# A change to a kernel

A Trainium2 kernel in Tile. Each change is traced through the code before it is run; then its result is given, and at the end why.

## The inputs

From the reference program:

~~~python
D_MODEL = 1024
BATCH = 1
SEQ = 256
DEPTH = 2
D_MIX = D_MODEL
HG_HEADS = 4
HG_DK = 128
HG_DV = 128
HG_W = HG_HEADS * HG_DV
HG_CHUNK = 64
NSA_HEADS = 8
NSA_KV_HEADS = 2
NSA_DH = 64
NSA_G = NSA_HEADS // NSA_KV_HEADS
NSA_W = NSA_HEADS * NSA_DH
KV_W = NSA_KV_HEADS * NSA_DH
CMP_BLOCK = 32
CMP_STRIDE = 16
CMP_HIDDEN = 128
SLC_BLOCK = 64
SLC_TOPK = 16
SLC_Q_BLOCK = 64
WINDOW = 512
Q_BLOCK = 128
FORCE_SCORE = 1e4
ROPE_THETA = 500000.0
ROPE_DIM = NSA_DH // 4
PLE_DIM = 256
RMS_EPS = 1e-6
IN_SPLITS = (HG_W,) * 5 + (NSA_W,) + (KV_W,) * 6 + (3 * NSA_HEADS, NSA_W)
IN_COLS = 5 * HG_W + NSA_W + 6 * KV_W + 3 * NSA_HEADS + NSA_W
kernel_name = "hymba_hgrn2_nsa_trunk"
_drawn_inputs = setup_inputs
def setup_inputs(seed: int = 0) -> dict:
    key = jax.random.key(seed)
    ks = jax.random.split(key, 16)
    n = jax.random.normal
    f32 = jnp.float32
    return {
        "x": n(ks[0], (BATCH, SEQ, D_MODEL), f32),
        "p": n(ks[1], (DEPTH, BATCH, SEQ, PLE_DIM), f32),
        "norm_g": 1.0 + 0.05 * n(ks[2], (DEPTH, D_MODEL), f32),
        "w_in": n(ks[3], (DEPTH, D_MODEL, IN_COLS), f32) * D_MODEL ** -0.5,
        "hgrn_lb": 0.5 * n(ks[4], (DEPTH, HG_HEADS * HG_DK), f32),
        "hgrn_onorm_g": 1.0 + 0.05 * n(ks[5], (DEPTH, HG_DV), f32),
        "nsa_qnorm_g": 1.0 + 0.05 * n(ks[6], (DEPTH, NSA_DH), f32),
        "nsa_knorm_g": 1.0 + 0.05 * n(ks[7], (DEPTH, 3, NSA_DH), f32),
        "cmp_pe": 0.1 * n(ks[8], (DEPTH, 2, CMP_BLOCK, NSA_DH), f32),
        "cmp_w1": n(ks[9], (DEPTH, 2, CMP_BLOCK * NSA_DH, CMP_HIDDEN), f32) * (CMP_BLOCK * NSA_DH) ** -0.5,
        "cmp_w2": n(ks[10], (DEPTH, 2, CMP_HIDDEN, NSA_DH), f32) * CMP_HIDDEN ** -0.5,
        "w_out": n(ks[11], (DEPTH, D_MIX, D_MODEL), f32) * (0.5 * D_MIX ** -0.5),
        "ple_norm_g": 1.0 + 0.05 * n(ks[12], (DEPTH, D_MODEL), f32),
        "w_pg": n(ks[13], (DEPTH, D_MODEL, D_MODEL), f32) * D_MODEL ** -0.5,
        "w_pp": n(ks[14], (DEPTH, PLE_DIM, D_MODEL), f32) * (0.5 * PLE_DIM ** -0.5),
    }
def setup_inputs(seed=0):
    import zlib
    import numpy as np
    out = dict(_drawn_inputs(seed))
    spreads = {}
    factors = {'norm_g': 3.066,
     'hgrn_onorm_g': 7.117,
     'nsa_qnorm_g': 8.0,
     'nsa_knorm_g': 8.0,
     'cmp_pe': 7.868,
     'ple_norm_g': 24.582}
    for name, (base, spread) in spreads.items():
        noise = np.random.default_rng([zlib.crc32(name.encode()), seed]).standard_normal(out[name].shape)
        drawn = base * np.exp(spread * noise) if base else spread * noise
        out[name] = __import__('jax').numpy.asarray(drawn.astype(out[name].dtype))
    for name, factor in factors.items():
        out[name] = (out[name] * factor).astype(out[name].dtype)
    return out
~~~

## The kernel

This version passes the check below.

~~~python
from contextlib import ExitStack
import numpy as np
import concourse.bass as bass
import concourse.tile as tile
from concourse import mybir
from concourse._compat import with_exitstack
F32 = mybir.dt.float32
F32R = mybir.dt.float32r
BF = mybir.dt.bfloat16
U8 = mybir.dt.uint8
AF = mybir.ActivationFunctionType
OP = mybir.AluOpType
AX = mybir.AxisListType
T, D, L = 256, 1024, 2
NK = D // 128
EPS = 1e-6
PAIRS = [(0, 4), (1, 5), (2, 6), (3, 7)]
HORD = [h for p in PAIRS for h in p]
LEV = [1, 2, 4, 8, 16, 32, 64]
SM_NG, SM_PG, SM_OG, SM_QG, SM_QR, SM_KC, SM_KR, SM_GQ, SM_GK, SM_PE, SM_N = \
    0, 8, 16, 17, 18, 19, 20, 22, 38, 70, 102
CN_ID, CN_CA, CN_CN, CN_CM, CN_RO, CN_VM, CN_BD, CN_KM, CN_N = \
    0, 128, 256, 496, 736, 768, 776, 904, 934
def in_groups():
    c = {}
    o = 0
    for n, w in (("hq", 512), ("hf", 512), ("hi", 512), ("hgo", 512), ("hz", 512), ("nq", 512),
                 ("kcm", 128), ("vcm", 128), ("ksl", 128), ("vsl", 128), ("kwn", 128),
                 ("vwn", 128), ("ng", 24), ("nz", 512)):
        c[n] = np.arange(o, o + w)
        o += w
    perm = np.concatenate([np.arange(h * 64, h * 64 + 64) for h in HORD])
    c["nq"] = c["nq"][perm]
    c["nz"] = c["nz"][perm]
    c["ng"] = c["ng"].reshape(3, 8)[:, HORD].reshape(-1)
    ch = []
    def two(n):
        ch.append((n + "0", c[n][:256]))
        ch.append((n + "1", c[n][256:]))
    two("hf")
    ch.append(("cm", np.concatenate([c["kcm"], c["vcm"]])))
    two("nq")
    ch.append(("kk", np.concatenate([c["ksl"], c["kwn"], c["ng"]])))
    ch.append(("vv", np.concatenate([c["vsl"], c["vwn"]])))
    two("hq")
    two("hi")
    two("nz")
    two("hz")
    two("hgo")
    return ch
CHUNKS = in_groups()
@with_exitstack
def trunk(ctx: ExitStack, tc: tile.TileContext, d):
    nc = tc.nc
    PE, V, S, G = nc.tensor, nc.vector, nc.scalar, nc.gpsimd
    cst = ctx.enter_context(tc.tile_pool(name="cst", bufs=1))
    wr = ctx.enter_context(tc.tile_pool(name="wr", bufs=3))
    wsp = ctx.enter_context(tc.tile_pool(name="wsp", bufs=2))
    act = ctx.enter_context(tc.tile_pool(name="act", bufs=1))
    tmp = ctx.enter_context(tc.tile_pool(name="tmp", bufs=2))
    ps = ctx.enter_context(tc.tile_pool(name="ps", bufs=1, space=bass.MemoryType.PSUM))
    def mmt(name="mm"):
        return ps.tile([128, 512], F32, name=name, tag="mm", bufs=3)
    def axt(name="ax"):
        return ps.tile([128, 512], F32, name=name, tag="ax", bufs=4)
    h = act.tile([128, NK, T], F32, name="h")
    for i in range(2):
        nc.sync.dma_start(out=h[:, 4 * i:4 * i + 4], in_=d["xT"][:, 4 * i:4 * i + 4])
    sm = []
    for l in range(L):
        s = cst.tile([128, SM_N], F32, name=f"sm{l}")
        sm.append(s)
    nc.sync.dma_start(out=sm[0], in_=d["sm"][0])
    cn = cst.tile([128, CN_N], F32, name="cn")
    hm = cst.tile([128, 8, 128], U8, name="hm")
    lbt = cst.tile([128, L, 4], F32, name="lbt")
    ones = cst.tile([128, 1], F32, name="ones")
    V.memset(ones, 1.0)
    mhalf = cst.tile([128, 16], F32, name="mhalf")
    V.memset(mhalf, -0.5)
    idf = cn[:, CN_ID:CN_ID + 128]
    idb = cst.tile([128, 128], BF, name="idb")
    cab = cst.tile([128, 128], BF, name="cab")
    cnb = cst.tile([128, 240], BF, name="cnb")
    lbv = cst.tile([128, 2, 4], F32, name="lbv")
    def late_consts():
        nc.sync.dma_start(out=cn, in_=d["cn"])
        hmf = wr.tile([128, 8, 128], F32, name="hmf", tag="raw")
        nc.sync.dma_start(out=hmf, in_=d["hm"])
        V.tensor_copy(hm, hmf)
        nc.sync.dma_start(out=lbt, in_=d["lb"])
        nc.sync.dma_start(out=sm[1], in_=d["sm"][1])
        V.tensor_copy(idb, idf)
        V.tensor_copy(cab, cn[:, CN_CA:CN_CA + 128])
        V.tensor_copy(cnb, cn[:, CN_CN:CN_CN + 240])
    AT = [cst.tile([128, 4, 128], F32, name=f"at{i}") for i in range(2)]
    for a in AT:
        G.memset(a, 0.0)
    nload = [0]
    def load(src, n, k=NK):
        raw = wr.tile([128, k * n], F32, name="raw", tag="raw")
        nc.sync.dma_start(out=raw, in_=src)
        return raw.rearrange("p (k n) -> p k n", k=k)
    def split(raw, n, k=NK):
        hi = wsp.tile([128, k, n], F32R, name="hi", tag="hi")
        lo = wsp.tile([128, k, n], F32R, name="lo", tag="lo")
        for a in range(0, k, 4):
            b = min(a + 4, k)
            i = nload[0]
            nload[0] += 1
            if i % 2 == 0:
                G.tensor_scalar(hi[:, a:b], raw[:, a:b], 1.0, 1.0, op0=OP.mult, op1=OP.mult)
            else:
                S.activation(hi[:, a:b], raw[:, a:b], AF.Copy)
            V.tensor_tensor(lo[:, a:b], raw[:, a:b], hi[:, a:b].bitcast(F32), op=OP.subtract)
        return hi, lo
    def xsplit(name):
        xh = act.tile([128, NK, T], F32R, name=name + "h", tag="xh", bufs=2)
        xl = act.tile([128, NK, T], F32R, name=name + "l", tag="xl", bufs=2)
        return xh, xl
    def scaled_split(x, src, g, k):
        S.activation(x[0][:, k], src, AF.Copy, scale=g)
        V.scalar_tensor_tensor(x[1][:, k], src, g, x[0][:, k].bitcast(F32), op0=OP.mult,
                               op1=OP.subtract)
    def proj_b(w, x, n=256):
        p = mmt()
        for j in range(n // 128):
            o = p[:, j * 256:(j + 1) * 256]
            c = slice(j * 128, (j + 1) * 128)
            for k in range(NK):
                PE.matmul(o, lhsT=w[0][:, k, c], rhs=x[0][:, k], start=k == 0, stop=False)
                PE.matmul(o, lhsT=w[0][:, k, c], rhs=x[1][:, k], start=False, stop=False)
                PE.matmul(o, lhsT=w[1][:, k, c], rhs=x[0][:, k], start=False, stop=k == NK - 1)
        return p.rearrange("p (j t) -> p j t", j=2)
    def proj_a(w, x, n, out, tt):
        c = slice(tt * 128, (tt + 1) * 128)
        for k in range(NK):
            PE.matmul(out, lhsT=x[0][:, k, c], rhs=w[0][:, k], start=k == 0, stop=False)
            PE.matmul(out, lhsT=x[0][:, k, c], rhs=w[1][:, k], start=False, stop=False)
            PE.matmul(out, lhsT=x[1][:, k, c], rhs=w[0][:, k], start=False, stop=k == NK - 1)
    def sq_acc(acc, src, k):
        t = tmp.tile([128, T], F32, name="sq")
        if k == 0:
            S.activation(acc, src, AF.Square)
        else:
            S.activation(t, src, AF.Square)
            G.tensor_tensor(acc, acc, t, op=OP.add)
    def row_stats(acc):
        p = axt("st")
        for tt in range(2):
            PE.matmul(p[:, tt:tt + 1], lhsT=acc[:, tt * 128:(tt + 1) * 128], rhs=ones,
                      start=True, stop=True)
        ve = tmp.tile([128, 2], F32, name="ve")
        V.tensor_scalar(ve, p[:, 0:2], 1.0 / D, EPS, op0=OP.mult, op1=OP.add)
        r = tmp.tile([128, 2], F32, name="r")
        G.tensor_tensor(r, ve, mhalf[:, 0:2], op=OP.pow)
        q = axt("rb")
        for tt in range(2):
            PE.matmul(q[:, tt * 128:(tt + 1) * 128], lhsT=r[:, tt:tt + 1].to_broadcast([128, 128]),
                      rhs=idf, start=True, stop=True)
        R = tmp.tile([128, T], F32, name="R")
        S.activation(R, q[:, 0:T], AF.Copy)
        return ve, r, R
    x = xsplit("xa")
    acc = tmp.tile([128, T], F32, name="acc")
    for k in range(NK):
        scaled_split(x, h[:, k], sm[0][:, SM_NG + k:SM_NG + k + 1], k)
        sq_acc(acc, h[:, k], k)
    for l in range(L):
        sml = sm[l]
        def scol(c, n=1):
            return sml[:, c:c + n]
        off = [0]
        wch = {}
        for name, cols in CHUNKS:
            wch[name] = (off[0], len(cols))
            off[0] += len(cols) * NK
        def chunk(name):
            o, n = wch[name]
            return split(load(d["w_in"][l, :, o:o + NK * n], n), n)
        w = chunk("hf0")
        if l == 0:
            late_consts()
        ve, r, R = row_stats(acc)
        Rb = R[:, None, :].to_broadcast([128, 2, T])
        e64 = tmp.tile([128, 2], F32, name="e64")
        V.tensor_scalar(e64, ve, EPS * 64.0, None, op0=OP.mult)
        e1 = tmp.tile([128, 2], F32, name="e1")
        V.tensor_scalar(e1, ve, EPS, None, op0=OP.mult)
        rh = tmp.tile([128, 2], F32, name="rh")
        V.tensor_scalar(rh, r, 0.5, None, op0=OP.mult)
        if l > 0:
            dl = tmp.tile([128, 4], F32, name="dl")
            V.tensor_tensor(dl, lbt[:, l], lbt[:, l - 1], op=OP.subtract)
            S.activation(lbv[:, 0], dl, AF.Sigmoid)
            S.activation(lbv[:, 1], dl, AF.Sigmoid, scale=-1.0)
        FG = act.tile([128, 4, T], F32, name="FG", tag="tF")
        KG = act.tile([128, 4, T], F32, name="KG", tag="tG")
        for c in range(2):
            if c:
                w = chunk("hf1")
            p = proj_b(w, x)
            fl = tmp.tile([128, 2, T], F32, name="fl", tag="t512", bufs=3)
            V.tensor_tensor(fl, p, Rb, op=OP.mult)
            hs = slice(2 * c, 2 * c + 2)
            S.activation(FG[:, hs], fl, AF.Sigmoid)
            S.activation(KG[:, hs], fl, AF.Sigmoid, scale=-1.0)
            if l > 0:
                for hd in range(2 * c, 2 * c + 2):
                    V.tensor_scalar(FG[:, hd], FG[:, hd], lbv[:, 1, hd:hd + 1], lbv[:, 0, hd:hd + 1],
                                    op0=OP.mult, op1=OP.add)
                    V.tensor_scalar(KG[:, hd], KG[:, hd], lbv[:, 1, hd:hd + 1], None, op0=OP.mult)
        w = chunk("cm")
        w1 = [load(d["w1"][l, :, v * 2048:(v + 1) * 2048], 128, 16) for v in range(2)]
        w2 = tmp.tile([128, 2, 64], F32, name="w2")
        nc.sync.dma_start(out=w2, in_=d["w2"][l])
        p = proj_b(w, x)
        XS = act.tile([128, 2, 2, T], F32, name="XS", tag="tQ")
        for g in range(2):
            gp = slice(64 * g, 64 * g + 64)
            V.tensor_tensor(XS[0:64, :, g, :], p[gp], R[gp, None, :].to_broadcast([64, 2, T]),
                            op=OP.mult)
            V.tensor_tensor(XS[64:128, :, g, 0:T - 1], p[gp, :, 1:T],
                            R[gp, None, 1:T].to_broadcast([64, 2, T - 1]), op=OP.mult)
        BL = act.tile([128, 2, 16, 2, 15], F32, name="BL", tag="tK")
        for v in range(2):
            for g in range(2):
                src = XS[:, v, g, 0:240].rearrange("p (c j two) -> p j c two", j=8, two=2)
                src2 = XS[:, v, g, 16:256].rearrange("p (c j two) -> p j c two", j=8, two=2)
                pe = scol(SM_PE + 16 * v, 16)
                V.tensor_tensor(BL[:, v, 0:8, g, :], src[:, :, :, 0],
                                pe[:, 0:8, None].to_broadcast([128, 8, 15]), op=OP.add)
                V.tensor_tensor(BL[:, v, 8:16, g, :], src2[:, :, :, 0],
                                pe[:, 8:16, None].to_broadcast([128, 8, 15]), op=OP.add)
        ph = axt("hid")
        hid = tmp.tile([128, 2, 30], F32, name="hid")
        hvr = tmp.tile([128, 4, 30], F32, name="hvr")
        for v in range(2):
            o = ph[:, v * 32:v * 32 + 30]
            for j in range(16):
                PE.matmul(o, lhsT=w1[v][:, j], rhs=BL[:, v, j].rearrange("p g c -> p (g c)"),
                          start=j == 0, stop=j == 15)
            S.activation(hid[:, v], o, AF.Tanh, scale=0.5)
        V.scalar_tensor_tensor(hvr, hid[:, 1, None, :].to_broadcast([128, 4, 30]), 1.0,
                               ph[:, None, 32:62].to_broadcast([128, 4, 30]), op0=OP.add, op1=OP.mult)
        hk = tmp.tile([128, 2, 15], F32, name="hk")
        V.scalar_tensor_tensor(hk.rearrange("p g c -> p (g c)"), hid[:, 0], 1.0, ph[:, 0:30],
                               op0=OP.add, op1=OP.mult)
        pk = axt("kc")
        for g in range(2):
            PE.matmul(pk[64 * g:64 * g + 64, 0:15], lhsT=w2[:, 0], rhs=hk[:, g], start=True, stop=True)
        PE.matmul(pk[0:120, 64:128], lhsT=hvr.rearrange("p a b -> p (a b)"), rhs=w2[:, 1],
                  start=True, stop=True)
        VCB = act.tile([128, 8, 64], F32, name="VCB")
        V.tensor_tensor(VCB[0:120], pk[0:120, None, 64:128].to_broadcast([120, 8, 64]),
                        cn[0:120, CN_VM:CN_VM + 8, None].to_broadcast([120, 8, 64]), op=OP.mult)
        kcr = tmp.tile([128, 15], F32, name="kcr")
        S.activation(kcr, pk[:, 0:15], AF.Copy, scale=0.5)
        kcs = tmp.tile([128, 15], F32, name="kcs")
        V.tensor_tensor(kcs, kcr, kcr, op=OP.mult)
        pk2 = axt("kc2")
        PE.matmul(pk2[:, 0:15], lhsT=cn[:, CN_BD:CN_BD + 128], rhs=kcs, start=True, stop=True)
        kcv = tmp.tile([128, 15], F32, name="kcv")
        V.tensor_scalar(kcv, pk2[:, 0:15], 1.0 / 64, EPS, op0=OP.mult, op1=OP.add)
        kci = tmp.tile([128, 15], F32, name="kci")
        G.tensor_tensor(kci, kcv, mhalf[:, 0:15], op=OP.pow)
        kcn = tmp.tile([128, 15], F32, name="kcn")
        V.scalar_tensor_tensor(kcn, kcr, scol(SM_KC), kci, op0=OP.mult, op1=OP.mult)
        KCB = tmp.tile([128, 2, 15], F32, name="KCB")
        V.tensor_tensor(KCB, kcn[:, None, :].to_broadcast([128, 2, 15]),
                        cn[:, CN_KM:CN_KM + 30].rearrange("p (g c) -> p g c", g=2), op=OP.mult)
        rt = cn[:, CN_RO:CN_RO + 32].rearrange("p (t x i) -> p t x i", t=2, x=2)
        rope = {}
        for nm, c0 in (("q", SM_GQ), ("k0", SM_GK), ("k1", SM_GK + 16)):
            t = tmp.tile([128, 2, 2, 2, 8], F32, name="rp" + nm)
            for x2 in range(2):
                V.tensor_tensor(t[:, :, x2], rt[:, :, x2, None, :].to_broadcast([128, 2, 2, 8]),
                                scol(c0, 16).rearrange("p (a i) -> p a i", a=2)[:, None]
                                .to_broadcast([128, 2, 2, 8]), op=OP.mult)
            rope[nm] = t
        def do_rope(xt, tab, tt, nh):
            v = xt[:, :, 0:16].rearrange("p h (a i) -> p h a i", a=2)
            ta = tmp.tile([128, nh, 2, 8], F32, name="ra", tag="ra")
            tb = tmp.tile([128, nh, 2, 8], F32, name="rb2", tag="rb2")
            V.tensor_tensor(ta, v, tab[:, tt, 0, None].to_broadcast([128, nh, 2, 8]), op=OP.mult)
            V.tensor_tensor(tb, v, tab[:, tt, 1, None].to_broadcast([128, nh, 2, 8]), op=OP.mult)
            V.tensor_tensor(v[:, :, 0], ta[:, :, 0], tb[:, :, 1], op=OP.subtract)
            V.tensor_tensor(v[:, :, 1], ta[:, :, 1], tb[:, :, 0], op=OP.add)
        qN = act.tile([128, 4, T], F32, name="qN", tag="tq0")
        qR = act.tile([128, 4, T], F32, name="qR", tag="tq1")
        for c in range(2):
            w = chunk(f"nq{c}")
            p = mmt()
            for tt in range(2):
                proj_a(w, x, 256, p[:, tt * 256:(tt + 1) * 256], tt)
            sq = tmp.tile([128, 512], F32, name="sqq", tag="t512", bufs=3)
            S.activation(sq, p, AF.Square)
            ss = tmp.tile([128, 2, 4], F32, name="ss")
            V.tensor_reduce(ss, sq.rearrange("p (t h e) -> p t h e", t=2, h=4), axis=AX.X, op=OP.add)
            vv = tmp.tile([128, 2, 4], F32, name="vv")
            V.tensor_tensor(vv, ss, e64[:, :, None].to_broadcast([128, 2, 4]), op=OP.add)
            rq = tmp.tile([128, 8], F32, name="rq")
            G.tensor_tensor(rq, vv.rearrange("p t h -> p (t h)"), mhalf[:, 0:8], op=OP.pow)
            qn = tmp.tile([128, 8, 64], F32, name="qn", tag="t512", bufs=3)
            V.tensor_tensor(qn, p.rearrange("p (h e) -> p h e", e=64),
                            rq[:, :, None].to_broadcast([128, 8, 64]), op=OP.mult)
            for which in range(2):
                if which:
                    for tt in range(2):
                        do_rope(qn[:, 4 * tt:4 * tt + 4], rope["q"], tt, 4)
                pt = axt("qt")
                for pr in range(2):
                    for tt in range(2):
                        PE.transpose(pt[:, pr * 256 + tt * 128:pr * 256 + tt * 128 + 128],
                                     qn[:, 4 * tt + 2 * pr:4 * tt + 2 * pr + 2].rearrange("p a e -> p (a e)"),
                                     idf)
                S.activation((qR if which else qN)[:, 2 * c:2 * c + 2].rearrange("p a t -> p (a t)"), pt,
                             AF.Copy, scale=scol(SM_QR if which else SM_QG))
        w = chunk("kk")
        kT = act.tile([128, 2, T], F32, name="kT", tag="tk")
        gt = act.tile([128, 2, 3, 8], F32, name="gt")
        ptk = axt("kt")
        kps = []
        for tt in range(2):
            p = mmt()[:, 0:280]
            proj_a(w, x, 280, p, tt)
            S.activation(gt[:, tt].rearrange("p a b -> p (a b)"), p[:, 256:280], AF.Tanh,
                         scale=rh[:, tt:tt + 1])
            sq = tmp.tile([128, 256], F32, name="sqk", tag="t512", bufs=3)
            S.activation(sq, p[:, 0:256], AF.Square)
            ss = tmp.tile([128, 4], F32, name="ssk")
            V.tensor_reduce(ss, sq.rearrange("p (h e) -> p h e", h=4), axis=AX.X, op=OP.add)
            vv = tmp.tile([128, 4], F32, name="vvk")
            V.scalar_tensor_tensor(vv, ss, 1.0 / 64, e1[:, tt:tt + 1].to_broadcast([128, 4]),
                                   op0=OP.mult, op1=OP.add)
            rk = tmp.tile([128, 4], F32, name="rk")
            G.tensor_tensor(rk, vv, mhalf[:, 0:4], op=OP.pow)
            kn = tmp.tile([128, 4, 64], F32, name="kn", tag="t512", bufs=3)
            V.tensor_tensor(kn, p[:, 0:256].rearrange("p (h e) -> p h e", e=64),
                            rk[:, :, None].to_broadcast([128, 4, 64]), op=OP.mult)
            for b in range(2):
                do_rope(kn[:, 2 * b:2 * b + 2], rope[f"k{b}"], tt, 2)
                PE.transpose(ptk[:, b * 256 + tt * 128:b * 256 + tt * 128 + 128],
                             kn[:, 2 * b:2 * b + 2].rearrange("p a e -> p (a e)"), idf)
        for b in range(2):
            S.activation(kT[:, b], ptk[:, b * 256:(b + 1) * 256], AF.Copy, scale=scol(SM_KR + b))
        V.tensor_scalar(gt, gt, 0.5, 0.5, op0=OP.mult, op1=OP.add)
        w = chunk("vv")
        Vn = act.tile([128, 2, 2, 2, 64], F32, name="Vn")
        p = mmt()
        for tt in range(2):
            proj_a(w, x, 256, p[:, tt * 256:(tt + 1) * 256], tt)
        for tt in range(2):
            S.activation(Vn[:, tt].rearrange("p a b e -> p (a b e)"), p[:, tt * 256:(tt + 1) * 256],
                         AF.Copy, scale=r[:, tt:tt + 1])
        pc = axt("sc")[:, 0:240].rearrange("p (t n) -> p t n", t=2)
        for tt in range(2):
            PE.matmul(pc[:, tt], lhsT=idb, rhs=cnb[:, tt * 120:(tt + 1) * 120], start=True, stop=False)
            for pr in range(4):
                PE.matmul(pc[:, tt, pr * 30:(pr + 1) * 30], lhsT=qN[:, pr, tt * 128:(tt + 1) * 128],
                          rhs=KCB.rearrange("p g c -> p (g c)"), start=False, stop=pr == 3)
        pcv = pc.rearrange("p t (h c) -> p (t h) c", c=15)
        mx = tmp.tile([128, 16], F32, name="mx")
        V.tensor_reduce(mx, pcv, axis=AX.X, op=OP.max)
        ec = tmp.tile([128, 16, 15], F32, name="ec")
        V.tensor_tensor(ec, pcv, mx[:, :, None].to_broadcast([128, 16, 15]), op=OP.subtract)
        S.activation(ec, ec, AF.Exp)
        V.tensor_tensor(ec, ec, cn[:, CN_CM:CN_CM + 240].rearrange("p (h c) -> p h c", c=15), op=OP.mult)
        sc = tmp.tile([128, 16], F32, name="scs")
        V.tensor_reduce(sc, ec, axis=AX.X, op=OP.add)
        V.tensor_scalar(sc, sc, 1e-30, None, op0=OP.max)
        V.reciprocal(sc, sc)
        V.tensor_tensor(sc.rearrange("p (t h) -> p t h", t=2), sc.rearrange("p (t h) -> p t h", t=2),
                        gt[:, :, 0], op=OP.mult)
        V.tensor_tensor(ec, ec, sc[:, :, None].to_broadcast([128, 16, 15]), op=OP.mult)
        ptc = axt("ptc")
        for tt in range(2):
            PE.transpose(ptc[0:120, tt * 128:(tt + 1) * 128],
                         ec[:, 8 * tt:8 * tt + 8].rearrange("p h c -> p (h c)"), idf)
        PC = act.tile([128, T], F32, name="PC")
        S.activation(PC[0:120], ptc[0:120, 0:T], AF.Copy)
        oN = act.tile([128, 4, T], F32, name="oN")
        nev = 0
        for pr in range(4):
            po = ps.tile([128, 512], F32, name="po", tag="po", bufs=1)[:, 0:T]
            PE.matmul(po, lhsT=VCB[0:120, 2 * pr:2 * pr + 2].rearrange("p a e -> p (a e)"),
                      rhs=PC[0:120], start=True, stop=False, skip_group_check=True)
            for tt in range(2):
                ns = 128 * (tt + 1)
                nm = tmp.tile([128, 2, 2], F32, name="nm")
                sums = tmp.tile([128, 2, 2], F32, name="sums")
                P = tmp.tile([128, 2, 2, ns], F32, name="P", tag="P")
                banks = []
                for par in range(2):
                    sv = axt("s")[:, 0:2 * ns].rearrange("p (b s) -> p b s", b=2)
                    pp_ = slice(64 * par, 64 * par + 64)
                    PE.matmul(sv, lhsT=qR[pp_, pr, tt * 128:(tt + 1) * 128], rhs=kT[pp_, :, 0:ns],
                              start=True, stop=False)
                    PE.matmul(sv[:, :, ns - 128:ns], lhsT=idb,
                              rhs=cab[:, None, :].to_broadcast([128, 2, 128]), start=False, stop=True)
                    banks.append(sv)
                for par in range(2):
                    V.tensor_reduce(nm[:, par], banks[par], axis=AX.X, op=OP.max, negate=True)
                    for b in range(2):
                        S.activation(P[:, par, b], banks[par][:, b], AF.Exp, bias=nm[:, par, b:b + 1],
                                     accum_out=sums[:, b, par:par + 1])
                V.reciprocal(sums, sums)
                V.tensor_tensor(sums, sums, gt[:, tt, 1:3, 2 * pr:2 * pr + 2], op=OP.mult)
                for par in range(2):
                    for b in range(2):
                        G.tensor_scalar(P[:, par, b], P[:, par, b], sums[:, b, par:par + 1], 1.0,
                                        op0=OP.mult, op1=OP.mult)
                nst = tt + 1
                if tt == 0:
                    pt = axt("pt").rearrange("p (a b s t) -> p a b s t", a=2, b=2, s=1)
                PT = tmp.tile([128, 2, 2, nst, 128], F32, name="PT", tag="PT")
                for par in range(2):
                    if tt == 1:
                        pt = axt("pt").rearrange("p (a b s t) -> p a b s t", a=1, b=2, s=2)
                    for b in range(2):
                        for st in range(nst):
                            PE.transpose(pt[:, par if tt == 0 else 0, b, st],
                                         P[:, par, b, st * 128:(st + 1) * 128], idf)
                    if tt == 1:
                        if nev % 2:
                            S.activation(PT[:, par], pt[:, 0], AF.Copy)
                        else:
                            V.tensor_copy(PT[:, par], pt[:, 0])
                        nev += 1
                if tt == 0:
                    S.activation(PT, pt, AF.Copy)
                for par in range(2):
                    for b in range(2):
                        for st in range(nst):
                            PE.matmul(po[64 * par:64 * par + 64, tt * 128:(tt + 1) * 128],
                                      lhsT=Vn[:, st, b, par], rhs=PT[:, par, b, st], start=False,
                                      stop=b == 1 and st == nst - 1, skip_group_check=True)
            S.activation(oN[:, pr], po, AF.Copy)
        Q0 = act.tile([128, 4, T], F32, name="Q0", tag="tq0")
        for c in range(2):
            w = chunk(f"hq{c}")
            p = proj_b(w, x)
            V.tensor_tensor(Q0[:, 2 * c:2 * c + 2], p, Rb, op=OP.mult)
        Vg = act.tile([128, 2, 4, 128], F32, name="Vg")
        for c in range(2):
            w = chunk(f"hi{c}")
            p = mmt()
            for tt in range(2):
                proj_a(w, x, 256, p[:, tt * 256:(tt + 1) * 256], tt)
            for tt in range(2):
                S.activation(Vg[:, tt, 2 * c:2 * c + 2].rearrange("p a e -> p (a e)"),
                             p[:, tt * 256:(tt + 1) * 256], AF.Copy, scale=r[:, tt:tt + 1])
        Qb = act.tile([128, 2, 4, 128], F32, name="Qb", tag="tQ")
        Kb = act.tile([128, 2, 4, 128], F32, name="Kb", tag="tK")
        Kt = [None, None]
        Qt = [None, None]
        def level(tt, i, Kx, Qx):
            pa = axt("lv").rearrange("p (h t) -> p h t", h=4)
            for hd in range(4):
                PE.matmul(pa[:, hd], lhsT=Kx[:, hd], rhs=Qx[:, hd], start=True, stop=True)
            V.copy_predicated(AT[tt], hm[:, i, None, :].to_broadcast([128, 4, 128]), pa)
        for tt in range(2):
            ts_ = slice(tt * 128, (tt + 1) * 128)
            level(tt, 7, KG[:, :, ts_], Q0[:, :, ts_])
            Q = Qb[:, tt]
            Qt[tt] = Q
            V.tensor_tensor(Q, Q0[:, :, ts_], FG[:, :, ts_], op=OP.mult)
            K = Kb[:, tt]
            Kt[tt] = K
            S.activation(K, KG[:, :, ts_], AF.Copy)
            tot = FG[:, :, ts_]
            for i, lv in enumerate(LEV):
                level(tt, i, K, Q)
                nb = 64 // lv
                tv = tot.rearrange("p h (b two) -> p h b two", two=2)
                te, to = tv[:, :, :, 0], tv[:, :, :, 1]
                sh = [128, 4, nb, lv]
                qv = Q.rearrange("p h (b two l) -> p h b two l", two=2, l=lv)[:, :, :, 1]
                kv = K.rearrange("p h (b two l) -> p h b two l", two=2, l=lv)[:, :, :, 0]
                if lv < 64 or tt == 1:
                    V.tensor_tensor(qv, qv, te[:, :, :, None].to_broadcast(sh), op=OP.mult)
                if lv < 64 or tt == 0:
                    V.tensor_tensor(kv, kv, to[:, :, :, None].to_broadcast(sh), op=OP.mult)
                if lv < 64:
                    nt = tmp.tile([128, 4, nb], F32, name=f"tot{lv}")
                    V.tensor_tensor(nt, te, to, op=OP.mult)
                    tot = nt
        pa = axt("lx")
        for hd in range(4):
            PE.matmul(pa[:, hd * 128:(hd + 1) * 128], lhsT=Kt[0][:, hd], rhs=Qt[1][:, hd], start=True,
                      stop=True)
        A2 = act.tile([128, 4, 128], F32, name="A2")
        S.activation(A2.rearrange("p h t -> p (h t)"), pa, AF.Copy)
        oG = act.tile([128, 4, T], F32, name="oG", tag="tq1")
        pr_ = axt("os")
        for c in range(2):
            po = axt("og").rearrange("p (h t) -> p h t", h=2)
            sqo = tmp.tile([128, 2, T], F32, name="sqo", tag="t512", bufs=3)
            for j in range(2):
                hd = 2 * c + j
                PE.matmul(po[:, j, 0:128], lhsT=Vg[:, 0, hd], rhs=AT[0][:, hd], start=True, stop=True)
                PE.matmul(po[:, j, 128:256], lhsT=Vg[:, 0, hd], rhs=A2[:, hd], start=True, stop=False)
                PE.matmul(po[:, j, 128:256], lhsT=Vg[:, 1, hd], rhs=AT[1][:, hd], start=False, stop=True)
            S.activation(sqo, po, AF.Square)
            S.activation(oG[:, 2 * c:2 * c + 2], po, AF.Copy, scale=scol(SM_OG))
            for j in range(2):
                for tt in range(2):
                    i = (2 * c + j) * 2 + tt
                    PE.matmul(pr_[:, i:i + 1], lhsT=sqo[:, j, tt * 128:(tt + 1) * 128], rhs=ones,
                              start=True, stop=True)
        vo = tmp.tile([128, 8], F32, name="vo")
        V.tensor_scalar(vo, pr_[:, 0:8], 1.0 / 128, EPS, op0=OP.mult, op1=OP.add)
        ro = tmp.tile([128, 8], F32, name="ro")
        G.tensor_tensor(ro, vo, mhalf[:, 0:8], op=OP.pow)
        for c in range(2):
            pb = axt("rob")
            for i in range(4):
                PE.matmul(pb[:, i * 128:(i + 1) * 128],
                          lhsT=ro[:, 4 * c + i:4 * c + i + 1].to_broadcast([128, 128]), rhs=idf,
                          start=True, stop=True)
            V.tensor_tensor(oG[:, 2 * c:2 * c + 2].rearrange("p h t -> p (h t)"),
                            oG[:, 2 * c:2 * c + 2].rearrange("p h t -> p (h t)"), pb, op=OP.mult)
        y = xsplit("y")
        def gate_chunk(name, dst, other):
            w = chunk(name)
            p = proj_b(w, x)
            z = tmp.tile([128, 2, T], F32, name="z", tag="t512", bufs=3)
            V.tensor_tensor(z, p, Rb, op=OP.mult)
            th = tmp.tile([128, 2, T], F32, name="th", tag="th", bufs=2)
            S.activation(th, z, AF.Tanh, scale=0.5)
            V.scalar_tensor_tensor(dst, th, 1.0, z if other is None else other, op0=OP.add, op1=OP.mult)
        def y_split(yf, k0, sc_):
            ys = slice(k0, k0 + 2)
            S.activation(y[0][:, ys], yf, AF.Copy, scale=sc_)
            V.scalar_tensor_tensor(y[1][:, ys], yf, sc_, y[0][:, ys].bitcast(F32), op0=OP.mult,
                                   op1=OP.subtract)
        for c in range(2):
            gz = tmp.tile([128, 2, T], F32, name="gz", tag="gz", bufs=2)
            gate_chunk(f"nz{c}", gz, None)
            V.tensor_tensor(gz, gz, oN[:, 2 * c:2 * c + 2], op=OP.mult)
            y_split(gz, 4 + 2 * c, 0.5)
        GG = act.tile([128, 4, T], F32, name="GG")
        for c in range(2):
            gate_chunk(f"hz{c}", GG[:, 2 * c:2 * c + 2], None)
        for c in range(2):
            s_ = slice(2 * c, 2 * c + 2)
            gate_chunk(f"hgo{c}", GG[:, s_], GG[:, s_])
            V.tensor_tensor(GG[:, s_], GG[:, s_], oG[:, s_], op=OP.mult)
            y_split(GG[:, s_], 2 * c, 0.25)
        pT = act.tile([128, 2, T], F32, name="pT", tag="tk")
        nc.sync.dma_start(out=pT, in_=d["pT"][l])
        wpp = load(d["w_pp"][l], 1024, 2)
        PPt = [act.tile([128, 4, T], F32, name=f"PPt{i}", tag=t) for i, t in enumerate(("tF", "tG"))]
        for c in range(4):
            p = mmt()
            for j in range(2):
                for k in range(2):
                    PE.matmul(p[:, j * 256:(j + 1) * 256],
                              lhsT=wpp[:, k, (2 * c + j) * 128:(2 * c + j + 1) * 128], rhs=pT[:, k],
                              start=k == 0, stop=k == 1)
            S.activation(PPt[c // 2][:, 2 * (c % 2):2 * (c % 2) + 2].rearrange("p a t -> p (a t)"), p, AF.Copy, scale=0.5)
        x = xsplit("xb")
        acc = tmp.tile([128, T], F32, name="acc")
        for c in range(4):
            w = split(load(d["w_out"][l, :, c * 2048:(c + 1) * 2048], 256), 256)
            p = proj_b(w, y)
            s_ = slice(2 * c, 2 * c + 2)
            V.tensor_tensor(h[:, s_], p, h[:, s_], op=OP.add)
            for k in range(2 * c, 2 * c + 2):
                scaled_split(x, h[:, k], scol(SM_PG + k), k)
                sq_acc(acc, h[:, k], k)
        w = split(load(d["w_pg"][l, :, 0:2048], 256), 256)
        _, _, R = row_stats(acc)
        Rb = R[:, None, :].to_broadcast([128, 2, T])
        if l + 1 < L:
            xn = xsplit("xa")
            acc = tmp.tile([128, T], F32, name="acc")
        for c in range(4):
            if c:
                w = split(load(d["w_pg"][l, :, c * 2048:(c + 1) * 2048], 256), 256)
            p = proj_b(w, x)
            s_ = slice(2 * c, 2 * c + 2)
            u = tmp.tile([128, 2, T], F32, name="u", tag="t512", bufs=3)
            V.tensor_tensor(u, p, Rb, op=OP.mult)
            th = tmp.tile([128, 2, T], F32, name="thg", tag="th", bufs=2)
            S.activation(th, u, AF.Tanh, scale=0.5)
            V.scalar_tensor_tensor(th, th, 1.0, PPt[c // 2][:, 2 * (c % 2):2 * (c % 2) + 2], op0=OP.add, op1=OP.mult)
            V.tensor_tensor(h[:, s_], h[:, s_], th, op=OP.add)
            if l + 1 < L:
                for k in range(2 * c, 2 * c + 2):
                    scaled_split(xn, h[:, k], sm[l + 1][:, SM_NG + k:SM_NG + k + 1], k)
                    sq_acc(acc, h[:, k], k)
            else:
                nc.sync.dma_start(out=d["yT"][:, s_], in_=h[:, s_])
        if l + 1 < L:
            x = xn
def constants():
    cn = np.zeros((128, CN_N), np.float32)
    cn[:, CN_ID:CN_ID + 128] = np.eye(128)
    i = np.arange(128)
    cn[:, CN_CA:CN_CA + 128] = np.where(i[None, :] > i[:, None], -1e30, 0.0)
    c_end = np.arange(15) * 16 + 31
    for tt in range(2):
        ok = c_end[None, :] <= (i + 128 * tt)[:, None]
        ok = np.tile(ok, (1, 8))
        cn[:, CN_CN + tt * 120:CN_CN + (tt + 1) * 120] = np.where(ok, 0.0, -1e30)
        cn[:, CN_CM + tt * 120:CN_CM + (tt + 1) * 120] = ok
    inv = (500000.0 ** (-np.arange(0, 16, 2, dtype=np.float64) / 16)).astype(np.float32)
    ang = (np.arange(T, dtype=np.float32)[:, None] * inv[None, :]).astype(np.float64)
    ro = np.stack([np.cos(ang), np.sin(ang)], 1).reshape(2, 128, 2, 8).transpose(1, 0, 2, 3)
    cn[:, CN_RO:CN_RO + 32] = ro.reshape(128, 32)
    rows = np.arange(120)
    vm = np.zeros((120, 8), np.float32)
    vm[rows, (rows // 30) * 2 + (rows % 30) // 15] = 0.5
    cn[:120, CN_VM:CN_VM + 8] = vm
    cn[:, CN_BD:CN_BD + 128] = (i[:, None] // 64) == (i[None, :] // 64)
    cn[:, CN_KM:CN_KM + 30] = (i[:, None] // 64) == (np.arange(30)[None, :] // 15)
    hm = np.zeros((128, 8, 128), np.float32)
    s, t = i[:, None], i[None, :]
    for n, lv in enumerate(LEV):
        hm[:, n] = (s // (2 * lv) == t // (2 * lv)) & ((s // lv) % 2 == 0) & ((t // lv) % 2 == 1)
    hm[:, 7] = s == t
    return cn, hm
def kernel(x, p, norm_g, w_in, hgrn_lb, hgrn_onorm_g, nsa_qnorm_g, nsa_knorm_g, cmp_pe, cmp_w1,
           cmp_w2, w_out, ple_norm_g, w_pg, w_pp):
    import concourse.bacc as bacc
    from concourse.bass_utils import run_bass_kernel_spmd
    f = lambda a: np.asarray(a)
    c = np.ascontiguousarray
    x, p, w_in, w_out, w_pg, w_pp = map(f, (x, p, w_in, w_out, w_pg, w_pp))
    def kt(w):
        return w.reshape(w.shape[0] // 128, 128, -1).transpose(1, 0, 2)
    a = {}
    a["xT"] = c(kt(x[0].T))
    a["pT"] = c(np.stack([kt(p[l, 0].T) for l in range(L)]))
    win = []
    for l in range(L):
        k = kt(w_in[l])
        win.append(np.concatenate([k[:, :, cols].reshape(128, -1) for _, cols in CHUNKS], 1))
    a["w_in"] = c(np.stack(win))
    rperm = np.concatenate([np.arange(512)] + [512 + np.arange(hh * 64, hh * 64 + 64) for hh in HORD])
    def chunked(w):
        return np.concatenate([kt(w)[:, :, j * 256:(j + 1) * 256].reshape(128, -1) for j in range(4)], 1)
    a["w_out"] = c(np.stack([chunked(w_out[l][rperm]) for l in range(L)]))
    a["w_pg"] = c(np.stack([chunked(w_pg[l]) for l in range(L)]))
    a["w_pp"] = c(np.stack([kt(w_pp[l]).reshape(128, -1) for l in range(L)]))
    w1 = f(cmp_w1).reshape(L, 2, 16, 128, 128)
    a["w1"] = c(w1.transpose(0, 3, 1, 2, 4).reshape(L, 128, -1))
    a["w2"] = c(f(cmp_w2).transpose(0, 2, 1, 3))
    sm = np.zeros((L, 128, SM_N), x.dtype)
    for l in range(L):
        sm[l, :, SM_NG:SM_NG + 8] = f(norm_g)[l].reshape(8, 128).T
        sm[l, :, SM_PG:SM_PG + 8] = f(ple_norm_g)[l].reshape(8, 128).T
        sm[l, :, SM_OG] = f(hgrn_onorm_g)[l]
        qg, kg = f(nsa_qnorm_g)[l], f(nsa_knorm_g)[l]
        def rot(g):
            g = g.copy()
            g[:16] = 1.0
            return np.tile(g, 2)
        sm[l, :, SM_QG] = np.tile(qg, 2)
        sm[l, :, SM_QR] = rot(qg)
        sm[l, :, SM_KC] = np.tile(kg[0], 2)
        sm[l, :, SM_KR] = rot(kg[1])
        sm[l, :, SM_KR + 1] = rot(kg[2])
        sm[l, :, SM_GQ:SM_GQ + 16] = qg[None, :16]
        sm[l, :, SM_GK:SM_GK + 16] = kg[1][None, :16]
        sm[l, :, SM_GK + 16:SM_GK + 32] = kg[2][None, :16]
        pe = f(cmp_pe)[l].reshape(2, 16, 128)
        sm[l, :, SM_PE:SM_PE + 32] = pe.transpose(2, 0, 1).reshape(128, 32)
    a["sm"] = sm
    a["lb"] = c(f(hgrn_lb).reshape(L, 4, 128).transpose(2, 0, 1))
    a["cn"], a["hm"] = constants()
    nc = bacc.Bacc("TRN2", target_bir_lowering=False, num_devices=1)
    d = {k: nc.dram_tensor(k, v.shape, mybir.dt.from_np(v.dtype), kind="ExternalInput").ap()
         for k, v in a.items()}
    d["yT"] = nc.dram_tensor("yT", (128, NK, T), F32, kind="ExternalOutput").ap()
    with tile.TileContext(nc) as tc:
        trunk(tc, d)
    r = run_bass_kernel_spmd(nc, [a], core_ids=[0])
    yT = r.results[0]["yT"]
    return c(yT.transpose(1, 0, 2).reshape(D, T).T)[None]
~~~

## The check

Each version is built for the chip and then run in the instruction-level simulator with its race detector on. The run must end, and the outputs must be finite and agree with the reference within bounds. A version can fail by a data race, a semaphore race, a deadlock, NaN or inf, wrong values, a read of memory that it has not written, or a refusal by the build. The simulator fills memory that was never written with NaN and refuses most reads of bytes that still belong to an earlier tile. Tile gives a tile its slot at its first write; tiles of one tag take their slots in the order in which the code first writes them, while other ready work may be reordered; a deadlock over slots is found when the kernel is built.

## Change 1, to the kernel above

~~~diff
--- before.py
+++ after.py
@@ -38,15 +38,15 @@
         ch.append((n + "0", c[n][:256]))
         ch.append((n + "1", c[n][256:]))
     two("hf")
+    two("hq")
+    two("hi")
     ch.append(("cm", np.concatenate([c["kcm"], c["vcm"]])))
     two("nq")
     ch.append(("kk", np.concatenate([c["ksl"], c["kwn"], c["ng"]])))
     ch.append(("vv", np.concatenate([c["vsl"], c["vwn"]])))
-    two("hq")
-    two("hi")
-    two("nz")
     two("hz")
     two("hgo")
+    two("nz")
     return ch
 CHUNKS = in_groups()
 @with_exitstack
@@ -210,19 +210,73 @@
                     V.tensor_scalar(FG[:, hd], FG[:, hd], lbv[:, 1, hd:hd + 1], lbv[:, 0, hd:hd + 1],
                                     op0=OP.mult, op1=OP.add)
                     V.tensor_scalar(KG[:, hd], KG[:, hd], lbv[:, 1, hd:hd + 1], None, op0=OP.mult)
+        Q0 = act.tile([128, 4, T], F32, name="Q0", tag="tQ0")
+        for c in range(2):
+            w = chunk(f"hq{c}")
+            p = proj_b(w, x)
+            V.tensor_tensor(Q0[:, 2 * c:2 * c + 2], p, Rb, op=OP.mult)
+        Vg = act.tile([128, 2, 4, 128], F32, name="Vg")
+        for c in range(2):
+            w = chunk(f"hi{c}")
+            p = mmt()
+            for tt in range(2):
+                proj_a(w, x, 256, p[:, tt * 256:(tt + 1) * 256], tt)
+            for tt in range(2):
+                S.activation(Vg[:, tt, 2 * c:2 * c + 2].rearrange("p a e -> p (a e)"),
+                             p[:, tt * 256:(tt + 1) * 256], AF.Copy, scale=r[:, tt:tt + 1])
+        Qb = act.tile([128, 2, 4, 128], F32, name="Qb", tag="tQ")
+        Kb = act.tile([128, 2, 4, 128], F32, name="Kb", tag="tK")
+        Kt = [None, None]
+        Qt = [None, None]
+        def level(tt, i, Kx, Qx):
+            pa = axt("lv").rearrange("p (h t) -> p h t", h=4)
+            for hd in range(4):
+                PE.matmul(pa[:, hd], lhsT=Kx[:, hd], rhs=Qx[:, hd], start=True, stop=True)
+            V.copy_predicated(AT[tt], hm[:, i, None, :].to_broadcast([128, 4, 128]), pa)
+        tots = [None, None]
+        for tt in range(2):
+            ts_ = slice(tt * 128, (tt + 1) * 128)
+            level(tt, 7, KG[:, :, ts_], Q0[:, :, ts_])
+            Qt[tt] = Qb[:, tt]
+            V.tensor_tensor(Qt[tt], Q0[:, :, ts_], FG[:, :, ts_], op=OP.mult)
+            Kt[tt] = Kb[:, tt]
+            S.activation(Kt[tt], KG[:, :, ts_], AF.Copy)
+            tots[tt] = FG[:, :, ts_]
+        for i, lv in enumerate(LEV):
+            for tt in range(2):
+                Q, K = Qt[tt], Kt[tt]
+                level(tt, i, K, Q)
+                nb = 64 // lv
+                tv = tots[tt].rearrange("p h (b two) -> p h b two", two=2)
+                te, to = tv[:, :, :, 0], tv[:, :, :, 1]
+                sh = [128, 4, nb, lv]
+                qv = Q.rearrange("p h (b two l) -> p h b two l", two=2, l=lv)[:, :, :, 1]
+                kv = K.rearrange("p h (b two l) -> p h b two l", two=2, l=lv)[:, :, :, 0]
+                if lv < 64 or tt == 1:
+                    V.tensor_tensor(qv, qv, te[:, :, :, None].to_broadcast(sh), op=OP.mult)
+                if lv < 64 or tt == 0:
+                    V.tensor_tensor(kv, kv, to[:, :, :, None].to_broadcast(sh), op=OP.mult)
+                if lv < 64:
+                    nt = tmp.tile([128, 4, nb], F32, name=f"tot{lv}", bufs=2)
+                    V.tensor_tensor(nt, te, to, op=OP.mult)
+                    tots[tt] = nt
         w = chunk("cm")
-        w1 = [load(d["w1"][l, :, v * 2048:(v + 1) * 2048], 128, 16) for v in range(2)]
+        w1 = []
+        for i in range(8):
+            t = wr.tile([128, 4, 128], F32, name="w1", tag="w1", bufs=2)
+            nc.sync.dma_start(out=t, in_=d["w1"][l, :, i * 512:(i + 1) * 512].rearrange("p (j n) -> p j n", n=128))
+            w1.append(t)
         w2 = tmp.tile([128, 2, 64], F32, name="w2")
         nc.sync.dma_start(out=w2, in_=d["w2"][l])
         p = proj_b(w, x)
-        XS = act.tile([128, 2, 2, T], F32, name="XS", tag="tQ")
+        XS = act.tile([128, 2, 2, T], F32, name="XS", tag="tqn")
         for g in range(2):
             gp = slice(64 * g, 64 * g + 64)
             V.tensor_tensor(XS[0:64, :, g, :], p[gp], R[gp, None, :].to_broadcast([64, 2, T]),
                             op=OP.mult)
             V.tensor_tensor(XS[64:128, :, g, 0:T - 1], p[gp, :, 1:T],
                             R[gp, None, 1:T].to_broadcast([64, 2, T - 1]), op=OP.mult)
-        BL = act.tile([128, 2, 16, 2, 15], F32, name="BL", tag="tK")
+        BL = act.tile([128, 2, 16, 2, 15], F32, name="BL", tag="tqr")
         for v in range(2):
             for g in range(2):
                 src = XS[:, v, g, 0:240].rearrange("p (c j two) -> p j c two", j=8, two=2)
@@ -238,7 +292,7 @@
         for v in range(2):
             o = ph[:, v * 32:v * 32 + 30]
             for j in range(16):
-                PE.matmul(o, lhsT=w1[v][:, j], rhs=BL[:, v, j].rearrange("p g c -> p (g c)"),
+                PE.matmul(o, lhsT=w1[4 * v + j // 4][:, j % 4], rhs=BL[:, v, j].rearrange("p g c -> p (g c)"),
                           start=j == 0, stop=j == 15)
             S.activation(hid[:, v], o, AF.Tanh, scale=0.5)
         V.scalar_tensor_tensor(hvr, hid[:, 1, None, :].to_broadcast([128, 4, 30]), 1.0,
@@ -286,8 +340,8 @@
             V.tensor_tensor(tb, v, tab[:, tt, 1, None].to_broadcast([128, nh, 2, 8]), op=OP.mult)
             V.tensor_tensor(v[:, :, 0], ta[:, :, 0], tb[:, :, 1], op=OP.subtract)
             V.tensor_tensor(v[:, :, 1], ta[:, :, 1], tb[:, :, 0], op=OP.add)
-        qN = act.tile([128, 4, T], F32, name="qN", tag="tq0")
-        qR = act.tile([128, 4, T], F32, name="qR", tag="tq1")
+        qN = act.tile([128, 4, T], F32, name="qN", tag="tqn")
+        qR = act.tile([128, 4, T], F32, name="qR", tag="tqr")
         for c in range(2):
             w = chunk(f"nq{c}")
             p = mmt()
@@ -379,7 +433,7 @@
                          ec[:, 8 * tt:8 * tt + 8].rearrange("p h c -> p (h c)"), idf)
         PC = act.tile([128, T], F32, name="PC")
         S.activation(PC[0:120], ptc[0:120, 0:T], AF.Copy)
-        oN = act.tile([128, 4, T], F32, name="oN")
+        oN = act.tile([128, 4, T], F32, name="oN", tag="tK")
         nev = 0
         for pr in range(4):
             po = ps.tile([128, 512], F32, name="po", tag="po", bufs=1)[:, 0:T]
@@ -429,69 +483,20 @@
                         nev += 1
                 if tt == 0:
                     S.activation(PT, pt, AF.Copy)
-                for par in range(2):
-                    for b in range(2):
-                        for st in range(nst):
+                for b in range(2):
+                    for st in range(nst):
+                        for par in range(2):
                             PE.matmul(po[64 * par:64 * par + 64, tt * 128:(tt + 1) * 128],
                                       lhsT=Vn[:, st, b, par], rhs=PT[:, par, b, st], start=False,
                                       stop=b == 1 and st == nst - 1, skip_group_check=True)
             S.activation(oN[:, pr], po, AF.Copy)
-        Q0 = act.tile([128, 4, T], F32, name="Q0", tag="tq0")
-        for c in range(2):
-            w = chunk(f"hq{c}")
-            p = proj_b(w, x)
-            V.tensor_tensor(Q0[:, 2 * c:2 * c + 2], p, Rb, op=OP.mult)
-        Vg = act.tile([128, 2, 4, 128], F32, name="Vg")
-        for c in range(2):
-            w = chunk(f"hi{c}")
-            p = mmt()
-            for tt in range(2):
-                proj_a(w, x, 256, p[:, tt * 256:(tt + 1) * 256], tt)
-            for tt in range(2):
-                S.activation(Vg[:, tt, 2 * c:2 * c + 2].rearrange("p a e -> p (a e)"),
-                             p[:, tt * 256:(tt + 1) * 256], AF.Copy, scale=r[:, tt:tt + 1])
-        Qb = act.tile([128, 2, 4, 128], F32, name="Qb", tag="tQ")
-        Kb = act.tile([128, 2, 4, 128], F32, name="Kb", tag="tK")
-        Kt = [None, None]
-        Qt = [None, None]
-        def level(tt, i, Kx, Qx):
-            pa = axt("lv").rearrange("p (h t) -> p h t", h=4)
-            for hd in range(4):
-                PE.matmul(pa[:, hd], lhsT=Kx[:, hd], rhs=Qx[:, hd], start=True, stop=True)
-            V.copy_predicated(AT[tt], hm[:, i, None, :].to_broadcast([128, 4, 128]), pa)
-        for tt in range(2):
-            ts_ = slice(tt * 128, (tt + 1) * 128)
-            level(tt, 7, KG[:, :, ts_], Q0[:, :, ts_])
-            Q = Qb[:, tt]
-            Qt[tt] = Q
-            V.tensor_tensor(Q, Q0[:, :, ts_], FG[:, :, ts_], op=OP.mult)
-            K = Kb[:, tt]
-            Kt[tt] = K
-            S.activation(K, KG[:, :, ts_], AF.Copy)
-            tot = FG[:, :, ts_]
-            for i, lv in enumerate(LEV):
-                level(tt, i, K, Q)
-                nb = 64 // lv
-                tv = tot.rearrange("p h (b two) -> p h b two", two=2)
-                te, to = tv[:, :, :, 0], tv[:, :, :, 1]
-                sh = [128, 4, nb, lv]
-                qv = Q.rearrange("p h (b two l) -> p h b two l", two=2, l=lv)[:, :, :, 1]
-                kv = K.rearrange("p h (b two l) -> p h b two l", two=2, l=lv)[:, :, :, 0]
-                if lv < 64 or tt == 1:
-                    V.tensor_tensor(qv, qv, te[:, :, :, None].to_broadcast(sh), op=OP.mult)
-                if lv < 64 or tt == 0:
-                    V.tensor_tensor(kv, kv, to[:, :, :, None].to_broadcast(sh), op=OP.mult)
-                if lv < 64:
-                    nt = tmp.tile([128, 4, nb], F32, name=f"tot{lv}")
-                    V.tensor_tensor(nt, te, to, op=OP.mult)
-                    tot = nt
         pa = axt("lx")
         for hd in range(4):
             PE.matmul(pa[:, hd * 128:(hd + 1) * 128], lhsT=Kt[0][:, hd], rhs=Qt[1][:, hd], start=True,
                       stop=True)
         A2 = act.tile([128, 4, 128], F32, name="A2")
         S.activation(A2.rearrange("p h t -> p (h t)"), pa, AF.Copy)
-        oG = act.tile([128, 4, T], F32, name="oG", tag="tq1")
+        oG = act.tile([128, 4, T], F32, name="oG", tag="tQ0")
         pr_ = axt("os")
         for c in range(2):
             po = axt("og").rearrange("p (h t) -> p h t", h=2)
@@ -534,19 +539,19 @@
             S.activation(y[0][:, ys], yf, AF.Copy, scale=sc_)
             V.scalar_tensor_tensor(y[1][:, ys], yf, sc_, y[0][:, ys].bitcast(F32), op0=OP.mult,
                                    op1=OP.subtract)
+        GG = act.tile([128, 4, T], F32, name="GG", tag="tQ")
+        for c in range(2):
+            gate_chunk(f"hz{c}", GG[:, 2 * c:2 * c + 2], None)
+        for c in range(2):
+            s_ = slice(2 * c, 2 * c + 2)
+            gate_chunk(f"hgo{c}", GG[:, s_], GG[:, s_])
+            V.tensor_tensor(GG[:, s_], GG[:, s_], oG[:, s_], op=OP.mult)
+            y_split(GG[:, s_], 2 * c, 0.25)
         for c in range(2):
             gz = tmp.tile([128, 2, T], F32, name="gz", tag="gz", bufs=2)
             gate_chunk(f"nz{c}", gz, None)
             V.tensor_tensor(gz, gz, oN[:, 2 * c:2 * c + 2], op=OP.mult)
             y_split(gz, 4 + 2 * c, 0.5)
-        GG = act.tile([128, 4, T], F32, name="GG")
-        for c in range(2):
-            gate_chunk(f"hz{c}", GG[:, 2 * c:2 * c + 2], None)
-        for c in range(2):
-            s_ = slice(2 * c, 2 * c + 2)
-            gate_chunk(f"hgo{c}", GG[:, s_], GG[:, s_])
-            V.tensor_tensor(GG[:, s_], GG[:, s_], oG[:, s_], op=OP.mult)
-            y_split(GG[:, s_], 2 * c, 0.25)
         pT = act.tile([128, 2, T], F32, name="pT", tag="tk")
         nc.sync.dma_start(out=pT, in_=d["pT"][l])
         wpp = load(d["w_pp"][l], 1024, 2)
~~~

### Trace

1. The diff, hunk by hunk.
 - `in_groups`: `hq` and `hi` move to after `hf`; `nz` moves to the end. This touches the column offsets of `w_in`.
 - HGRN block hoisted before `cm`: `Q0` has the new tag `tQ0`; `Vg`, `Qb` (tag `tQ`) and `Kb` (tag `tK`) are made here; the levels interleave over `tt` through `tots`.
 - `w1`: eight tiles [128,4,128], tag `w1`, bufs=2, in place of two `raw` loads. The matmul index becomes `w1[4 * v + j // 4][:, j % 4]`.
 - `XS` moves to tag `tqn`, `BL` to `tqr`, `qN` to `tqn`, `qR` to `tqr`.
 - `oN` had its own slot and now has tag `tK`.
 - The PV matmuls into `po` change order from par/b/st to b/st/par.
 - The old HGRN block goes, but `lx` (`lhsT=Kt[0][:, hd], rhs=Qt[1][:, hd]`) stays after the attention. `oG` moves to `tQ0`.
 - `GG` moves to tag `tQ`; the gate chunks run hz, hgo, nz.

2. Offsets. The device builds `wch` by iterating `CHUNKS`, and the host concatenates `for _, cols in CHUNKS`. Both follow the same list and chunks are fetched by name, so the order is free. Closed.

3. Hoisted block, inputs. `Q0` needs `Rb` and `x`, both made before. `Vg` needs `r`. `FG` and `KG` are complete after the `hf` loop, including the l=1 adjustment by `lbv`. `hm` is written in `late_consts`, called before. `AT` is memset once, then the masks overwrite every s<=t entry in each layer. Each layer's AT reads (`og`) precede the next layer's `copy_predicated`, which Tile's tracked dependencies order.

4. Level loop. First trip lv=1, tt=0: `nb`=64, `tots[0]` is `FG[:, :, 0:128]`, and `nt` is [128,4,64] in tag `tot1`. tt=1 writes the second `tot1` tile; with bufs=2 both live. Middle trip lv=8: `nb`=8, `tots` is [128,4,16], `nt` is [128,4,8]. Last trip lv=64: `nb`=1, `tots` is [128,4,2]; tt=0 updates K only and tt=1 updates Q only. Each tag has two tiles per layer, one per tt, and each is last read at the next level. The layer-1 tiles find them released. The arithmetic equals the old order per tt. Closed.

5. `w1` tiles. The host layout is [v][j][n], so columns i*512..+512 are v=i//4, j=4*(i%4)..+3. For v=1, j=9: tile 4+2=6, inner 1, column 6*512+128=3200=2048+9*128. Correct. Could bufs=2 lock up? The DMA of tile 2 waits for the j=0..3 matmuls, which need `BL`, `XS` and the `cm` projection. The `cm` weight load comes before the w1 DMAs in the code. `w2` sits behind tile 7 but is needed only after hid. Tile 7 needs tile 5 released, which needs only v=1 matmuls into the same `ph`. No cycle.

6. Space, per partition. Before: tq0, tq1, tQ, tK, oN, GG at 4096 B each = 24576 B. After: tQ0, tQ, tK, tqn, tqr = 20480 B, plus w1 2*2048 = 4096 B, sum 24576 B. Unchanged.

7. Tags `tqn` and `tqr`. `XS` is last read by the `BL` adds and `BL` by the hid matmuls; both precede the first writes of `qN` and `qR` with no dependence the other way. `BL` holds 960 floats and `qR` 1024; the slot takes the larger. `XS` upper half lacks column 255; `src2[..., 0]` reads even columns up to 254. Closed.

8. Tag `tK`: `Kb`, then `oN`, bufs=1 from the pool `act`. Who still reads `Kb` when `oN` is first written? The first write is `S.activation(oN[:, pr], po, AF.Copy)` at pr=0. The last reader of `Kb` is `PE.matmul(pa[...], lhsT=Kt[0][:, hd], ...)` for `lx`, which the code places after the whole pr loop. A tile's release depends on all its accessors, so `oN` cannot get its slot until `lx` has run.

9. Can `lx` run early? Its operands `Kt[0]` and `Qt[1]` are ready long before, so data does not hold it. Its output is `axt("lx")`, tag `ax`, bufs=4, and tiles of one tag are first written in code order. All the `s` and `pt` tiles of pr=0..3 come first. Can those all be written without `oN`?
 - pr=0: `po` is filled; its evacuation into `oN[:, 0]` blocks. `po` has bufs=1, so pr=1's `po` gets no slot.
 - pr=1: scores, P and PT proceed. The two PT tiles (tmp, bufs=2) fill, for tt=0 and tt=1, but their only readers write the blocked `po`.
 - pr=2, tt=0: both `s` tiles evacuate into P, and the transposes fill `pt`. The copy to PT needs a PT slot, which is held, so that `ax` bank stays held (1).
 - pr=2, tt=1: two `pt` tiles are filled and cannot drain (3 held). P slots still free, since the transposes have read them.
 - pr=3, tt=0: the `s` tiles pass through the one remaining slot one after another, then `pt` takes it (4 held).
 - pr=3, tt=1: `axt("s")` finds no slot, and `lx` is behind it in the tag's order.
 The cycle closes: `oN` waits on `Kb`, `Kb` on `lx`, `lx` on the `ax` slots, those on PT, PT on `po` for pr=1, and `po` on the `oN` write. It does not depend on timing, and it occurs in layer 0.

10. Tags `tQ0` and `tQ`. `Q0` is last read in the hoisted block, before `oG`. `Qb` is last read by `lx`, and `GG` is first written after it in code with no reverse dependence. Neither adds a cycle.

11. PV order. The two par values write partitions 0-63 and 64-127 of the `po` bank. The opening matmul of `VCB` with start=True clears the bits of the whole bank in all four quadrants and sets them across its 256 columns, and the later ones accumulate. Each `stop` still falls at b==1 and the last st for its par. Interleaving disjoint quadrants keeps the sums; Kb's problem is separate.

12. Gate order. `y` indices 0..3 come from GG and 4..7 from gz; `proj_b(w, y)` reads all eight after both. Closed.

13. Ranking. The one fault is the shared slot `tK`: `oN` is written while `Kb` has a later reader, and the `ax`, PT and `po` slots prevent that reader from being hoisted. It holds on every schedule, so a slot deadlock reported at build is the forecast.

Verdict before the run: it deadlocks (chance of passing: 3 in 100).

### Result

The version deadlocked.

~~~text
DeadlockException: Deadlock detected!
Tile w1_3134 (needed by I-3135, InstDMACopy from kernel.py::267) is waiting for a slot of tag 'w1' (without tag= or offset=, a tile's tag is its name) of pool 'wr' (bufs=2); all of that tag's slots are held by w1_3130, w1_3132.
Tile pT_1970 (needed by I-1971, InstDMACopy from kernel.py::556) is waiting for a slot of tag 'tk' of pool 'act' (bufs=1); all of that tag's slots are held by kT_1025.
Tile po_1297 (needed by I-1298, InstMatmult from kernel.py::440) is waiting for a slot of tag 'po' (without tag= or offset=, a tile's tag is its name) of pool 'ps' (bufs=1); all of that tag's slots are held by po_1220.
Tile oN_1219 (needed by I-1296, InstActivation from kernel.py::492) is waiting for a slot of tag 'tK' of pool 'act' (bufs=1); all of that tag's slots are held by Kb_524.
Tile mm_1781 (needed by I-1782, InstMatmult from kernel.py::131) is waiting for a slot of tag 'mm' (without tag= or offset=, a tile's tag is its name) of pool 'ps' (bufs=3); all of that tag's slots are held by mm_1592, mm_1654, mm_1716.
Tile hi_1907 (needed by I-1911, InstActivation from kernel.py::114) is waiting for a slot of tag 'hi' (without tag= or offset=, a tile's tag is its name) of pool 'wsp' (bufs=2); all of that tag's slots are held by hi_1775, hi_1841.
Tile PT_1398 (needed by I-1403, InstActivation from kernel.py::485) is waiting for a slot of tag 'PT' (without tag= or offset=, a tile's tag is its name) of pool 'tmp' (bufs=2); all of that tag's slots are held by PT_1321, PT_1352.
Tile raw_2070 (needed by I-2071, InstDMACopy from kernel.py::102) is waiting for a slot of tag 'raw' (without tag= or offset=, a tile's tag is its name) of pool 'wr' (bufs=3); all of that tag's slots are held by raw_1905, raw_1972, raw_2003.
Tile s_1488 (needed by I-1489, InstMatmult from kernel.py::451) is waiting for a slot of tag 'ax' of pool 'ps' (bufs=4); all of that tag's slots are held by pt_1397, pt_1430, pt_1436, pt_1474.
[cut]
~~~

## Trying a fix

Steps 8 and 9 found it: oN_1219 waits on Kb_524, po_1297 on po_1220, PT_1398 on PT_1321 and PT_1352, and s_1488 on four pt tiles. The repair puts `lx`, last reader of `Kb`, ahead of attention; a separate `oN` slot would cost 4096 B.

~~~diff
--- before.py
+++ after.py
@@ -261,4 +261,10 @@
                     V.tensor_tensor(nt, te, to, op=OP.mult)
                     tots[tt] = nt
+        pa = axt("lx")
+        for hd in range(4):
+            PE.matmul(pa[:, hd * 128:(hd + 1) * 128], lhsT=Kt[0][:, hd], rhs=Qt[1][:, hd], start=True,
+                      stop=True)
+        A2 = act.tile([128, 4, 128], F32, name="A2")
+        S.activation(A2.rearrange("p h t -> p (h t)"), pa, AF.Copy)
         w = chunk("cm")
         w1 = []
@@ -491,10 +497,4 @@
                                       stop=b == 1 and st == nst - 1, skip_group_check=True)
             S.activation(oN[:, pr], po, AF.Copy)
-        pa = axt("lx")
-        for hd in range(4):
-            PE.matmul(pa[:, hd * 128:(hd + 1) * 128], lhsT=Kt[0][:, hd], rhs=Qt[1][:, hd], start=True,
-                      stop=True)
-        A2 = act.tile([128, 4, 128], F32, name="A2")
-        S.activation(A2.rearrange("p h t -> p (h t)"), pa, AF.Copy)
         oG = act.tile([128, 4, T], F32, name="oG", tag="tQ0")
         pr_ = axt("os")
~~~

After the level loop `Kt[0]` and `Qt[1]` are final, so `lx` gives the same product and `Kb` is free before `oN`. `A2` keeps its own slot, so the space total stays. The `w1` loads still run ahead of their readers with two slots, but their matmuls need nothing from later tiles. A fault hidden behind this deadlock, in values or in the cut part of the message, is the remaining risk, and a modest one. Chance of passing: 90 in 100.

The patched version passed the check.

The run confirms that the cycle is gone and no second fault shows in the check; the patched version was not run on a chip. The patch cures the fault for the check and keeps every part of the change. It gives up only the late place of `lx`, so `A2` now holds its own slot through the attention. No run tested a separate slot for `oN`.

## Why change 1 failed

The deciding rule comes from the stated check: tiles of one tag are first written in code order. Ready operands therefore could not bring `lx` ahead of the attention's `ax` tiles. The message gives the slot holders; that `lx` stands behind them is read from the code. Before the change `oN` had its own slot, and `Kb` followed `BL` on `tK`, after the attention.

On a chip. The build stops while the instructions are being ordered, so no program exists and nothing reaches a chip.

On a chip. The build stops while the instructions are being ordered, so no program exists and nothing reaches a chip.

The trace in hindsight. The forecast was right. Step 8 found the shared slot, and step 9 decided the case by showing why `lx` could not run early; its count of held `ax` banks agrees with the message. The result does not contradict step 5: the printed `w1_3134` wait stands far later in the id order, and the patched version keeps the eight `w1` tiles with bufs=2 and passes. It also keeps the `tqn`, `tqr`, `tQ0` and `tQ` sharing, which agrees with steps 7 and 10, although there `Qb` is released earlier because `lx` has moved.

To carry over. When a tile is moved onto a single-buffered tag, find the last reader of the tile that holds the slot. If that reader stands later in the code, check whether it waits, through its data or through the tag of its own output, for work that cannot proceed before the new tile is written.
